# A change to a kernel

A Trainium2 kernel in raw Bass. Each change is traced through the code before it is run; then its result is given, and at the end why.

## The inputs

From the reference program:

~~~python
D_MODEL = 1024
BATCH = 1
SEQ = 512
DEPTH = 1
ATT_HEADS = 8
ATT_HEAD_DIM = 64
IDX_HEADS = 8
IDX_HEAD_DIM = 64
TOPK_MAX = 256
Q_BLOCK = 128
RET_HEADS = 4
RET_HEAD_DIM = 128
RET_CHUNK = 128
ROPE_THETA = 10000.0
ATT_WIDTH = ATT_HEADS * ATT_HEAD_DIM
RET_WIDTH = RET_HEADS * RET_HEAD_DIM
MIX_WIDTH = ATT_WIDTH + RET_WIDTH
IN_SPLITS = (ATT_WIDTH, ATT_WIDTH, ATT_WIDTH, IDX_HEADS * IDX_HEAD_DIM, IDX_HEAD_DIM, IDX_HEADS,
             RET_WIDTH, RET_WIDTH, RET_WIDTH, RET_WIDTH)
IN_WIDTH = sum(IN_SPLITS)
N_GROUPS = 4
EXPERTS_PER_GROUP = 8
N_EXPERTS = N_GROUPS * EXPERTS_PER_GROUP
EXPERT_TOPK = 2
D_EXPERT = 256
N_MOD = 6
EPS = 1e-6
kernel_name = 'hybrid_dsa_retention_hmoe_block'
_drawn_inputs = setup_inputs
def setup_inputs(seed: int = 0) -> dict:
    key = jax.random.key(seed)
    ks = jax.random.split(key, 20)
    f32 = jnp.float32
    nrm = lambda k, shape, s: jax.random.normal(k, shape, f32) * s
    L = DEPTH
    x = jax.random.normal(ks[0], (BATCH, SEQ, D_MODEL), f32)
    c = jax.random.normal(ks[1], (BATCH, D_MODEL), f32)
    positions = (jax.random.randint(ks[2], (BATCH, 1), 0, 1024) + jnp.arange(SEQ)[None, :]).astype(jnp.int32)
    return {
        'x': x,
        'c': c,
        'positions': positions,
        'g_pre_mix': 1.0 + nrm(ks[3], (L, D_MODEL), 0.05),
        'w_ada': nrm(ks[4], (L, D_MODEL, N_MOD * D_MODEL), 0.5 * D_MODEL ** -0.5),
        'b_ada': nrm(ks[5], (L, N_MOD * D_MODEL), 0.02),
        'w_in': nrm(ks[6], (L, D_MODEL, IN_WIDTH), D_MODEL ** -0.5),
        'w_out': nrm(ks[7], (L, MIX_WIDTH, D_MODEL), MIX_WIDTH ** -0.5),
        'g_post_mix': 1.0 + nrm(ks[8], (L, D_MODEL), 0.05),
        'g_pre_ffn': 1.0 + nrm(ks[9], (L, D_MODEL), 0.05),
        'w_group': nrm(ks[10], (L, D_MODEL, N_GROUPS), D_MODEL ** -0.5),
        'b_group': nrm(ks[11], (L, N_GROUPS), 0.01),
        'w_expert': nrm(ks[12], (L, D_MODEL, N_EXPERTS), D_MODEL ** -0.5),
        'b_expert': nrm(ks[13], (L, N_EXPERTS), 0.01),
        'w_gate_exp': nrm(ks[14], (L, N_EXPERTS, D_MODEL, D_EXPERT), D_MODEL ** -0.5),
        'w_up_exp': nrm(ks[15], (L, N_EXPERTS, D_MODEL, D_EXPERT), D_MODEL ** -0.5),
        'w_down_exp': nrm(ks[16], (L, N_EXPERTS, D_EXPERT, D_MODEL), D_EXPERT ** -0.5),
        'g_post_ffn': 1.0 + nrm(ks[17], (L, D_MODEL), 0.05),
    }
def setup_inputs(seed=0):
    import zlib
    import numpy as np
    out = dict(_drawn_inputs(seed))
    spreads = {}
    factors = {'b_group': 3.057, 'b_expert': 2.802, 'g_post_ffn': 3.832}
    for name, (base, spread) in spreads.items():
        noise = np.random.default_rng([zlib.crc32(name.encode()), seed]).standard_normal(out[name].shape)
        drawn = base * np.exp(spread * noise) if base else spread * noise
        out[name] = __import__('jax').numpy.asarray(drawn.astype(out[name].dtype))
    for name, factor in factors.items():
        out[name] = (out[name] * factor).astype(out[name].dtype)
    return out
~~~

## The kernel

This version passes the check below. Parts that the changes do not touch are left out, as marked.

~~~python
from contextlib import ExitStack
import math
import numpy as np
import concourse.bass as bass
from concourse import mybir
P = 128
D = 1024
S = 512
NB = S // P
KD = D // P
HEADS, DH = 8, 64
RHEADS, RDH = 4, 128
TOPK = min(256, S // 4)
NG, EPG = 4, 8
NE = NG * EPG
F = 256
KF = F // P
EPS = 1e-6
NEG = -1.0e30
TAKEN = -3.0e38
IDX_SCALE = (HEADS ** -0.5) * (DH ** -0.5)
ATT_SCALE = DH ** -0.5
MAGIC = 1.5 * 2.0 ** 23
TWO_PI = (6.28125, 0.0019350051879882812, 3.019916050268e-07)
# ... lines 25 to 31 stand in the diff
PAIRED = FIXED + WIDE
UNITS = ([(p, p + 1) for p in range(0, FIXED, 2)] + [(p, p + 1) for p in range(PAIRED, PAIRED + AHEAD, 2)]
         + [(p,) for p in range(FIXED, PAIRED)] + [(p, p + 1) for p in range(PAIRED + AHEAD, NE, 2)])
NU = len(UNITS)
ORDER = [p for places in UNITS for p in places]
POS = {p: n for n, p in enumerate(ORDER)}
UNIT_OF = {p: u for u, places in enumerate(UNITS) for p in places}
SLOT_OF = {p: POS[p] % SLOTS for p in ORDER}
TURN_OF = {p: POS[p] // SLOTS for p in ORDER}
LET_IN = {u: [p for p in ORDER[SLOTS:] if UNIT_OF[ORDER[POS[p] - SLOTS]] == u] for u in range(NU)}
NT = NU + NOV
NOBODY = 8 * S
assert NEARLY <= FIXED and SLOTS <= FIXED
RING = 4
CHUNK = KD * 512
SLOT = KD * F * 2 + KF * D
ALU = mybir.AluOpType
ACT = mybir.ActivationFunctionType
AX = mybir.AxisListType.X
# ... lines 51 to 63 left out
C_ID, C_CAUSAL, C_LT, C_ONES, C_FREQ, C_IOTA = 0, 128, 256, 384, 512, 576
# ... lines 65 to 69 left out
NCONST = C_ZERO + 1
# ... lines 71 to 91 left out
class Plan:
    def __init__(self):
        self.bank, self.before, last = {}, {}, {}
        self.tp, self.sc, self.rope, self.unit, self.scores = {}, {}, {}, {}, 0
        self.v = {}
        def use(name, bank, width=1):
# ... lines 98 to 104 left out
        def score(name, counted=True):
# ... lines 106 to 190 left out
def build(nc, t, out):
    plan = Plan()
    steps = plan.steps
    with ExitStack() as ctx:
        def sb(name, words, dt=F32, parts=P):
            return ctx.enter_context(nc.sbuf_tensor(name, [parts, words], dt))
        def sem(name):
            return ctx.enter_context(nc.semaphore(name))
        psum = ctx.enter_context(nc.psum_tensor("psum", [P, 8 * 512], F32))
        ps = [psum[:, i * 512:(i + 1) * 512] for i in range(8)]
        ring = sb("ring", RING * SLOT)
# ... lines 202 to 209 stand in the diff
        cst = sb("cst", NCONST)
        cosT = sb("cosT", NB * 64)
        sinT = sb("sinT", NB * 64)
        sm = sb("sm", 256)
        rb = sb("rb", 36)
        posi = sb("posi", NB, I32)
        pid_t = sb("pid_t", NT, U32)
        tok_t = sb("tok_t", NT, U32)
        ctl = sb("ctl", NOV + 1 + NE, I32)
        gix = sb("gix", 1, U32)
        six = sb("six", 1, U32)
        x3 = xs[:, :].rearrange("p (b d) -> p b d", b=NB)
        hT3 = hT[:, :].rearrange("p (k t) -> p k t", k=KD)
        ident = cst[:, C_ID:C_ID + P]
        ones = cst[:, C_ONES:C_ONES + P]
# ... lines 225 to 227 left out
        qiT = work[:, 6144:8192].rearrange("p (c t) -> p c t", c=4)
        kiT = work[:, 8192:8704]
        decay = xs[:, 2048:4096].rearrange("p (h t) -> p h t", h=RHEADS)
        xn = work[:, 0:4096].rearrange("p (b d) -> p b d", b=NB)
        accA = work[:, 4096:6144].rearrange("p (m n) -> p m n", m=2)
        ato = work[:, 6144:8192].rearrange("p (b e) -> p b e", b=NB)
        Rsb = work[:, 0:2048].rearrange("p (b e) -> p b e", b=NB)
        def tail(s):
            return ring[:, s * SLOT + CHUNK:(s + 1) * SLOT]
        qrT = tail(0).rearrange("p (c t) -> p c t", c=4)
        krT = tail(1).rearrange("p (c t) -> p c t", c=4)
        vr = tail(2).rearrange("p (b e) -> p b e", b=NB)
        gr = tail(3).rearrange("p (b e) -> p b e", b=NB)
        def chunk(n, cols=512):
# ... lines 242 to 250 stand in the diff
        cc, sc_, cg, cb = cols(0, 8), cols(8, 8), cols(16, 8), cols(24, 16)
        gs1, sh1 = cols(40, 8), cols(48, 8)
        ss1, r1 = cols(56, 4), cols(60, 4)
        posf = cols(64, 4)
# ... lines 255 to 267 left out
        landed = [sem(f"landed{s}") for s in range(RING)]
# ... lines 269 to 272 left out
        half_in = [sem(f"half_in{s}") for s in range(RING)]
# ... lines 274 to 278 left out
        unit_done, tp_done, sc_done, o_done = sem("unit_done"), sem("tp_done"), sem("sc_done"), sem("o_done")
        rope_ab, roped = sem("rope_ab"), sem("roped")
        evac = sem("evac")
# ... lines 282 to 286 left out
        R_ready, ret_ss, ret_sq, ret_ready = sem("R_ready"), sem("ret_ss"), sem("ret_sq"), sem("ret_ready")
# ... lines 288 to 290 left out
        res_ready, res_ss, res_sq = sem("res_ready"), sem("res_ss"), sem("res_sq")
        h2_ready = sem("h2_ready")
        h2_out = [sem("h2_out0"), sem("h2_out1")]
        g_sub, g_exped, d_sub, d_exped = sem("g_sub"), sem("g_exped"), sem("d_sub"), sem("d_exped")
        oh_ready, rank_done, slot_ready, table_done, tok_ready = (
# ... lines 296 to 302 stand in the diff
        xt_mm, xt_ev, ht_mm, ht_ev = sem("xt_mm"), sem("xt_ev"), sem("ht_mm"), sem("ht_ev")
        gu_mm, gu_exp, gu_step, hid_ready = sem("gu_mm"), sem("gu_exp"), sem("gu_step"), sem("hid_ready")
        y_mm, y_evA, y_evV = sem("y_mm"), sem("y_evA"), sem("y_evV")
        y_out = [sem("y_out0"), sem("y_out1")]
# ... lines 307 to 320 left out
        h2_dram = nc.dram_tensor("h2_rows", [S, D], F32, kind="Internal").ap()
        y_dram = nc.dram_tensor("pair_rows", [2 * S, D], F32, kind="Internal").ap()
# ... lines 323 to 336 left out
        def bank(use):
            return ps[plan.bank[use]]
        def read_out(use):
# ... lines 340 to 350 left out
            return {"modA": lambda: (gs_ready, 2),
# ... lines 352 to 358 left out
                    "rank": lambda: (early_ready, 1),
                    "wout": lambda: (mix_n, use[1] + 1)}[kind]()
        def take(pe, use):
            for earlier in plan.before[use]:
                pe.wait_ge(*read_out(earlier))
            return ps[plan.bank[use]]
        def used_up(item):
            kind, what = item
            if kind == "ada":
                return ada_done, what + 1
            if kind == "in":
                return unit_done, plan.unit[("unit", what, NB - 1)] + 1
# ... lines 371 to 377 stand in the diff
        HID = [work[:, 2560 + i * F:2560 + (i + 1) * F] for i in range(2)]
        HT = [work[:, 8192 + i * KF * P:8192 + (i + 1) * KF * P].rearrange("p (i c) -> p i c", i=KF) for i in range(2)]
        XT_BANK, GU_BANK, HT_BANK, Y_BANK = (2, 3), (4, 5), 1, (0, 6, 7)
        YG = [at.rearrange("p (j d) -> p j d", j=2) for at in (work[:, 4 * D:6 * D], work[:, 6 * D:8 * D],
                                                               hT[:, 0:2 * D], hT[:, 2 * D:4 * D])]
        def load_gate_up(sp, e, s, signal):
            w = KD * F
            at = gate_and_up(s)
            sp.dma_start(at[:, 0:w], pick(wg_d, e)).then_inc(signal, 16)
            sp.dma_start(at[:, w:2 * w], pick(wu_d, e)).then_inc(signal, 16)
        def load_down(sp, e, s, signal):
            sp.dma_start(down_rows(s), pick(wd_d, e)).then_inc(signal, 16)
        def pick(ap, e):
            return ap[e, :, :] if isinstance(e, int) else ap[bass.ds(e, 1), :, :].rearrange("a p n -> (a p) n")
        def land(eng, n):
            eng.wait_ge(landed[n % RING], 16 * (n // RING + 1))
        def iT(h, j):
            at = (0, 512, 896, 1152)[j] + (h % 2) * 1280
# ... lines 396 to 398 left out
        def each_overflow(eng, work_on):
            eng.wait_ge(ctl_ready, 1)
            count = eng.value_load(ctl[0:1, NOV:NOV + 1], min_val=0, max_val=NOV)
# ... lines 402 to 404 left out
        RELU = [retbuf[:, i * 512:(i + 1) * 512] for i in range(2)]
        SMX = [xs[:, i * 512:(i + 1) * 512] for i in range(2)]
        PEX = [xs[:, 1024 + i * 512:1536 + i * 512] for i in range(2)]
        PTS = [retbuf[:, 1536 + i * 512:2048 + i * 512] for i in range(2)]
        NH = len(AHEADS)
        MIXN = [work[:, i * D:(i + 1) * D] for i in range(2)]
        H2 = [work[:, i * D:(i + 1) * D] for i in (2, 7)]
        G2 = work[:, 3 * D:4 * D]
        H2T = [work[:, (4 + i) * D:(5 + i) * D].rearrange("p (k t) -> p k t", k=KD) for i in range(2)]
        JUNK = work[:, 6 * D:7 * D]
# ... lines 415 to 421 stand in the diff
        EL, EMAX, ET, EM, O1, EL2, EMAX2, O2 = (rt(512, EPG), rt(544, 1), rt(548, EPG), rt(580, 1), rt(584, EPG),
# ... lines 423 to 449 stand in the diff
            for n, (kind, what) in enumerate(ITEMS):
                s = n % RING
                if n >= RING:
                    sp.wait_ge(*used_up(ITEMS[n - RING]))
                if kind == "ada":
                    cuts = (0, KD // 4, KD // 2, KD) if n == RING - 1 else (0, KD // 2, KD) if n < RING else (0, KD)
# ... lines 456 to 469 left out
            sp.wait_ge(sc_done, plan.sc[("idx",) + IHEADS[-1]] + 1)
            sp.dma_start(w_router[:, :, 0:NG], w_grp).then_inc(router_in, 16)
            sp.dma_start(w_router[:, :, NG:NG + NE], w_exp).then_inc(router_in, 16)
            for e in (0, 3):
                sp.wait_ge(*used_up(LAST_IN[e]))
                load_gate_up(sp, e, e, gu_in[e])
            sp.wait_ge(tp_done, plan.tp[("pt", NH - 1)] + 1)
            sp.wait_ge(it_ready, NB * RHEADS)
            sp.dma_start(x3, t["x"].rearrange("a (b p) d -> (a p) b d", p=P)).then_inc(x_again, 16)
# ... lines 479 to 484 stand in the diff
                load_down(sp, e, e, down_in[e])
            sp.wait_ge(h2_ready, NB)
# ... lines 487 to 492 stand in the diff
                    if place not in named:
                        if len(named) == FIXED:
                            sp.wait_ge(order_ready, 1)
                        named[place] = sp.value_load(ctl[0:1, NOV + 1 + place:NOV + 2 + place], min_val=0,
                                                     max_val=NE - 1)
                    sp.wait_ge(gu_mm, u + 1)
                    load_gate_up(sp, named[place], SLOT_OF[place], gu_in[SLOT_OF[place]])
                for place in LET_IN.get(u - 1, []):
                    sp.wait_ge(y_mm, 2 * u)
                    load_down(sp, named[place], SLOT_OF[place], down_in[SLOT_OF[place]])
            sp.wait_ge(y_mm, 2 * NU)
            def overflow(o):
                sp.wait_ge(ov_go, o + 1)
                e = sp.value_load(ctl[0:1, bass.ds(o, 1)], min_val=0, max_val=NE - 1)
# ... lines 507 to 514 left out
        def _(pe):
# ... lines 516 to 528 left out
            def turn(name, b):
# ... lines 530 to 536 left out
                mm.then_inc(tp_done, 1)
# ... lines 538 to 560 left out
            for b in range(NB):
# ... lines 562 to 564 left out
                for k in range(KD - 2):
                    mm = turn_in(k, b)
                    if b == NB - 1:
                        mm.then_inc(tp_done, 1)
            for k in range(KD - 2, KD):
# ... lines 570 to 572 left out
                mm.then_inc(tp_done, 1)
            def mod(m):
                pe.wait_ge(ada_done, 2 * m + 2)
                for n in range(2):
                    o = take(pe, ("MOD", m, n))
                    pe.matmul(o[:, :], ones, accB[:, n * 512:(n + 1) * 512], start=True, stop=True).then_inc(mod_done, 1)
# ... lines 579 to 602 left out
            def turn_ret(b):
# ... lines 604 to 607 left out
                mm.then_inc(tp_done, 1)
# ... lines 609 to 616 left out
            def att_turn(u):
# ... lines 618 to 622 left out
                mm.then_inc(tp_done, 1)
# ... lines 624 to 634 left out
            def turn_att(b):
# ... lines 636 to 639 left out
                mm.then_inc(tp_done, 1)
# ... lines 641 to 643 left out
            def project():
# ... lines 645 to 659 left out
                def turn_h2(b):
                    pe.wait_ge(h2_ready, b + 1)
                    for q in range(2):
# ... lines 663 to 666 left out
                        mm.then_inc(tp_done, 1)
                def route(b):
                    pe.wait_ge(*brought(("h2", b, 1)))
# ... lines 670 to 683 left out
                for b in range(NB + 1):
# ... lines 685 to 688 left out
                    if b == NB:
                        mod(5)
                        stream(take(pe, ("rank",)), 1)
                    if 1 <= b <= NB:
                        turn_h2(b - 1)
                route(NB - 1)
# ... lines 695 to 703 stand in the diff
                stream(ps[0], 3)
                pe.wait_ge(early_ready, 1)
                o = take(pe, ("early",))
                for n in range(2 * NB):
                    mm = pe.matmul(o[:, 0:FIRST_UNITS], EARLY_IN[:, n, :], EARLY_PAIR[:, :, n], start=(n == 0),
# ... lines 709 to 711 left out
            def late_rows():
                pe.wait_ge(slot_ready, 1)
                o = take(pe, ("table",))
                for n in range(2 * NB):
                    mm = pe.matmul(o[:, 0:2 * NT], IN_ROW[:, n, :], IN_BOTH[:, n, :, :], start=(n == 0),
                                   stop=(n == 2 * NB - 1))
                mm.then_inc(table_done, 1)
            for s in steps:
# ... lines 720 to 734 left out
                    ret_scores(s[1])
                elif s[0] == "reto":
                    ret_values(s[1])
                elif s[0] == "attt":
                    turn_att(s[1])
# ... lines 740 to 750 stand in the diff
            def both(slot):
                return gate_and_up(slot).rearrange("p (m k n) -> p k m n", m=2, k=KD)
            def down_of(slot):
                return down_rows(slot).rearrange("p (i n) -> p i n", i=KF)
            def gate_up(u):
                for place in UNITS[u]:
                    pe.wait_ge(gu_in[SLOT_OF[place]], 32 * (TURN_OF[place] + 1))
# ... lines 758 to 762 left out
                for k in range(KD):
                    for h, place in enumerate(UNITS[u]):
                        rows = slice(h * n, (h + 1) * n)
# ... lines 766 to 776 left out
            def down(u):
                for place in UNITS[u]:
                    pe.wait_ge(down_in[SLOT_OF[place]], 16 * (TURN_OF[place] + 1))
                pe.wait_ge(ht_ev, u + 1)
                r = P // len(UNITS[u])
                for n in range(2):
# ... lines 783 to 786 left out
                    for i in range(KF):
                        for h, place in enumerate(UNITS[u]):
                            rows = slice(h * r, (h + 1) * r)
# ... lines 790 to 804 left out
            def overflow(o):
                pe.wait_ge(ov_x, o * 16 + 16)
                rows = XG[0].rearrange("p (q k) -> p k q", k=KD)
# ... lines 808 to 826 left out
            pe.wait_ge(y_evA, NU)
            pe.wait_ge(y_evV, NU)
            each_overflow(pe, overflow)
        @block.scalar
        def _(act):
# ... lines 832 to 847 left out
            a.activation(r1, ss1, ACT.Sqrt, bias=eps, scale=1.0 / D).then_inc(x_sq, 1)
# ... lines 849 to 851 left out
            def bring(use, dst):
                act.wait_ge(tp_done, plan.tp[use] + 1)
# ... lines 854 to 859 left out
            for k in range(0, KD, 2):
                act.wait_ge(tp_done, k + 1)
# ... lines 862 to 864 left out
            a.activation(sinT[:, :], sinT[:, :], ACT.Sin).then_inc(trig_ready, 1)
            a.activation(cosT[:, :], cosT[:, :], ACT.Sin).then_inc(trig_ready, 1)
            act.dma_start(G1, prow(t["g_post_mix"], D)).then_inc(post_in, 16)
            act.dma_start(S2, prow(t["g_pre_ffn"], D)).then_inc(post_in, 16)
            act.dma_start(rb[:, 0:NG], prow(t["b_group"], NG)).then_inc(post_in, 16)
            act.dma_start(rb[:, NG:NG + NE], prow(t["b_expert"], NE)).then_inc(post_in, 16)
            into = {"qi": qiT, "qr": qrT, "kr": krT, "ka": kaT, "qa": qaT}
            for s in steps:
                if s in plan.v:
                    name, b = s[1:]
                    act.wait_ge(unit_done, plan.unit[s] + 1)
                    a.activation((vr if name == "vr" else va)[:, b, :], bank(s)[:, :], ACT.Copy).then_inc(v_ready, 1)
                elif s[0] == "unit" and s[1] == "gr":
                    act.wait_ge(unit_done, plan.unit[s] + 1)
                    a.activation(gr[:, s[2], :], bank(s)[:, :], ACT.Exp, scale=-1.0).then_inc(g_exp, 1)
# ... lines 880 to 885 left out
                elif s[0] == "idx":
                    b, h = s[1:]
                    i, n = IHEADS.index((b, h)), (b + 1) * P
                    act.wait_ge(sc_done, plan.sc[s] + 1)
                    if i >= 2:
                        act.wait_ge(relu_used, i - 1)
                    a.activation(RELU[i % 2][:, 0:n], bank(s)[:, 0:n], ACT.Relu).then_inc(relu_ready, 1)
                elif s[0] == "att":
# ... lines 894 to 897 left out
                    if u >= 2:
                        act.wait_ge(tp_done, plan.tp[("pt", u - 2)] + 1)
# ... lines 900 to 906 left out
                elif s[0] == "attt":
                    if s[1] == 0:
                        act.wait_ge(unit_done, len(plan.unit))
                    bring(s, hT3[:, 0:4, s[1] * P:(s[1] + 1) * P])
                elif s[0] == "reto":
                    h = s[1]
                    if h == 0:
                        act.wait_ge(sc_done, plan.sc[("att", NH - 1)] + 1)
                        act.dma_start(G2, prow(t["g_post_ffn"], D)).then_inc(g2_in, 16)
                    act.wait_ge(o_done, NH + h + 1)
                    a.activation(Rsb[:, :, h * RDH:(h + 1) * RDH],
                                 bank(s)[:, :].rearrange("p (b e) -> p b e", b=NB), ACT.Copy).then_inc(R_ready, 1)
                elif s[0] == "RETN":
                    act.wait_ge(ret_ss, RHEADS)
# ... lines 921 to 923 left out
                elif s[0] == "OUT":
                    for b in range(NB + 1):
                        if b < NB:
                            w = plan.bank[("wout", b)] * 512
                            act.wait_ge(wout_done, b + 1)
                            a.activation(JUNK, psum[:, w:w + D], ACT.Square, accum_out=ssm[:, b:b + 1]).then_inc(mix_ss, 1)
                            act.wait_ge(mix_ss, b + 1)
                            a.activation(rm[:, b:b + 1], ssm[:, b:b + 1], ACT.Sqrt, bias=eps,
                                         scale=1.0 / D).then_inc(mix_sq, 1)
# ... lines 933 to 937 left out
                        if b < NB:
# ... lines 939 to 941 left out
                            a.activation(r2[:, b:b + 1], ss2[:, b:b + 1], ACT.Sqrt, bias=eps,
                                         scale=1.0 / D).then_inc(res_sq, 1)
# ... lines 944 to 947 left out
            def turned(u):
                if u >= 2:
                    act.wait_ge(gu_mm, u - 1)
                for q in range(2):
                    act.wait_ge(xt_mm, 2 * u + 1 + q)
                    a.activation(XT[u % 2][:, 4 * q:4 * q + 4, :],
                                 ps[XT_BANK[q]][:, :].rearrange("p (k c) -> p k c", k=4), ACT.Copy).then_inc(xt_ev, 1)
            def gated(u):
# ... lines 956 to 958 left out
                a.activation(EG[u % 2], ps[GU_BANK[u % 2]][:, 0:F], ACT.Exp, scale=-1.0).then_inc(gu_exp, 1)
# ... lines 960 to 965 left out
            def downed(u):
# ... lines 967 to 971 left out
                a.activation(YO[u % 2][:, 0:512], ps[Y_BANK[(2 * u) % 3]][:, :], ACT.Identity, bias=zero,
                             scale=row_wt[:, u:u + 1]).then_inc(y_evA, 1)
# ... lines 974 to 983 left out
            def overflow(o):
# ... lines 985 to 990 left out
                a.activation(EG[0], ps[4][:, 0:F], ACT.Exp, scale=-1.0).then_inc(ov_exp, 1)
                act.wait_ge(ov_ht, o + 1)
                a.activation(HT[0].rearrange("p i c -> p (i c)"), ps[HT_BANK][:, 0:KF * P], ACT.Copy).then_inc(ov_htev, 1)
# ... lines 994 to 996 left out
            act.wait_ge(y_out[0], 16 * (NU // 2))
# ... lines 998 to 1001 left out
            rows = y_dram.rearrange("(b p j) d -> b p j d", b=NB, j=2)
            for b in range(NB):
                act.dma_start(YG[b], rows[b]).then_inc(y_back[b], 16)
            for b in range(NB):
# ... lines 1006 to 1008 left out
                a.activation(yr[:, b:b + 1], yss[:, b:b + 1], ACT.Sqrt, bias=eps, scale=1.0 / D).then_inc(y_sq, 1)
        @block.vector
        def _(dve):
            v = nc.vector
            chained = [0]
            def link(ins):
                chained[0] += 1
                ins.then_inc(v_chain, 1)
                dve.wait_ge(v_chain, chained[0])
# ... lines 1018 to 1050 left out
            def angles():
# ... lines 1052 to 1064 left out
                v.tensor_scalar(cosT[:, :], cosT[:, :], math.pi / 2, None, ALU.add).then_inc(ang_ready, 1)
# ... lines 1066 to 1079 left out
            for k in range(1, KD, 2):
                dve.wait_ge(tp_done, k + 1)
# ... lines 1082 to 1084 left out
            def rotate(s):
# ... lines 1086 to 1089 left out
                dve.wait_ge(unit_done, plan.unit[s] + 1)
# ... lines 1091 to 1103 left out
            def mask_of(b):
                at = (None, 0, 256, 640)[b]
# ... lines 1106 to 1119 left out
            def first_best(x, best, marks, least, numbers, n, chosen):
                link(v.tensor_reduce(best.rearrange("p b n -> p (b n)"), x, AX, ALU.max))
# ... lines 1122 to 1124 left out
                link(v.tensor_reduce(least.rearrange("p b n -> p (b n)"), marks, AX, ALU.min))
                link(v.tensor_tensor(chosen, marks, least.to_broadcast([P, NB, n]), ALU.is_equal))
            def routing():
                def numbers(n):
                    return cst[:, C_IOTA:C_IOTA + n].unsqueeze(1).to_broadcast([P, NB, n])
                def flat(x):
                    return x.rearrange("p b n -> p (b n)")
                dve.wait_ge(router_done, NB)
                relay(v.tensor_tensor(LG, bank(("router",))[:, 0:144].rearrange("p (b n) -> p b n", b=NB),
# ... lines 1134 to 1145 stand in the diff
                v.tensor_tensor(flat(DSUB), flat(EMAX2), flat(EMAX), ALU.subtract).then_inc(d_sub, 1)
                for b in range(NB):
                    for oh, o in ((OH1, O1), (OH2, O2)):
                        last = v.tensor_tensor(oh[:, b, :].rearrange("p (g e) -> p g e", g=NG),
                                               SG[:, b, :].unsqueeze(2).to_broadcast([P, NG, EPG]),
                                               o[:, b, :].unsqueeze(1).to_broadcast([P, NG, EPG]), ALU.mult)
                link(last)
                v.tensor_tensor(CUM[:, 0, :], OH1[:, 0, :], OH2[:, 0, :], ALU.add)
                relay(v.tensor_tensor(OH, OH1, OH2, ALU.add), oh_ready, 1)
                for b in range(1, NB):
                    ins = v.tensor_tensor(CUM[:, b, :], CUM[:, b - 1, :], OH[:, b, :], ALU.add)
                    if b < NB - 1:
# ... lines 1158 to 1164 stand in the diff
                                            op0=ALU.is_lt, op1=ALU.mult))
                link(v.tensor_tensor(EARLY_MUL, BOTH[:, :, :, 0:NEARLY],
                                     EARLY_AT.unsqueeze(1).to_broadcast([P, 2, NB, NEARLY]), ALU.mult))
                link(v.tensor_reduce(EARLY_POS, EARLY_MUL.rearrange("p j b e -> p (j b) e"), AX, ALU.add))
                link(v.tensor_scalar(SECOND, EARLY_POS, float(P), None, ALU.is_gt))
                v.tensor_tensor(EARLY_PAIR[:, 1, :].rearrange("p (j b) -> p j b", j=2),
                                SECOND.rearrange("p (j b) -> p j b", j=2),
                                cst[:, C_PAIR:C_PAIR + 2 * NB].rearrange("p (b j) -> p j b", j=2), ALU.mult)
                link(v.scalar_tensor_tensor(out=EARLY_ROW, in0=SECOND, scalar=float(-P), in1=EARLY_POS, op0=ALU.mult,
                                            op1=ALU.add))
                v.tensor_tensor(EARLY_PAIR[:, 0, :].rearrange("p (j b) -> p j b", j=2),
                                cst[:, C_PAIR:C_PAIR + 2 * NB].rearrange("p (b j) -> p j b", j=2),
                                EARLY_PAIR[:, 1, :].rearrange("p (j b) -> p j b", j=2), ALU.subtract)
                v.tensor_tensor(EARLY_IN, EARLY_ROW.unsqueeze(2).to_broadcast([P, 2 * NB, P]),
# ... lines 1179 to 1199 left out
                v.tensor_scalar(ctl[:, NOV + 1:NOV + 1 + NE], WHOLE, float(NE - 1), None, ALU.add).then_inc(order_ready, 1)
# ... lines 1201 to 1247 left out
                v.tensor_tensor(IN_TILE, IN_TILE, cst[:, C_PAIR:C_PAIR + 2 * NB].unsqueeze(2).to_broadcast(
                    [P, 2 * NB, NT]), ALU.mult).then_inc(slot_ready, 1)
# ... lines 1250 to 1254 left out
                v.tensor_copy(ctl[:, NOV:NOV + 1], BINC[:, NE - 1:NE]).then_inc(ctl_ready, 1)
                dve.wait_ge(table_done, 1)
                v.tensor_copy(row_wt, bank(("table",))[:, NT:2 * NT]).then_inc(wt_ready, 1)
# ... lines 1258 to 1261 left out
            for s in steps:
# ... lines 1263 to 1288 left out
                elif s[0] == "att":
# ... lines 1290 to 1292 left out
                    dve.wait_ge(sc_done, plan.sc[s] + 1)
# ... lines 1294 to 1314 left out
                elif s[0] == "ret":
# ... lines 1316 to 1322 left out
                    for j in range(NB):
                        n = S - j * P
                        dve.wait_ge(sc_done, plan.sc[("ret", h, j)] + 1)
                        v.tensor_tensor(iT(h, j), bank(("ret", h, j))[:, 0:n], decay[:, h, 0:n],
                                        ALU.mult).then_inc(it_ready, 1)
                elif s[0] == "reto":
                    h = s[1]
                    if h == 0:
                        dve.wait_ge(roped, len(plan.rope))
# ... lines 1332 to 1371 left out
                elif s[0] == "OUT":
                    for b in range(NB):
# ... lines 1374 to 1382 left out
                        dve.wait_ge(res_sq, b + 1)
                        link(v.reciprocal(ss2[:, b:b + 1], r2[:, b:b + 1]))
                        if b >= 2:
                            dve.wait_ge(tp_done, plan.tp[("h2", b - 2, 1)] + 1)
                            dve.wait_ge(h2_out[b % 2], 16)
# ... lines 1388 to 1392 left out
                    for n in range(2):
                        c = slice(n * 512, (n + 1) * 512)
                        v.tensor_tensor(G2[:, c], bank(("MOD", 5, n))[:, :], G2[:, c], ALU.mult).then_inc(mod_ready, 1)
                    routing()
            def gate(u):
# ... lines 1398 to 1403 left out
                v.tensor_tensor(e, g[:, 0:F], e, ALU.mult).then_inc(gu_step, 1)
                dve.wait_ge(gu_step, 3 * u + 3)
                v.tensor_tensor(HID[u % 2], g[:, F:2 * F], e, ALU.mult).then_inc(hid_ready, 1)
# ... lines 1407 to 1418 left out
            def overflow(o):
# ... lines 1420 to 1424 left out
                v.tensor_tensor(EG[0], ps[4][:, 0:F], EG[0], ALU.mult).then_inc(ov_step, 1)
                dve.wait_ge(ov_step, o * 3 + 3)
                v.tensor_tensor(HID[0], ps[4][:, F:2 * F], EG[0], ALU.mult).then_inc(ov_hid, 1)
# ... lines 1428 to 1430 left out
            dve.wait_ge(y_out[0], 16 * (NU // 2))
# ... lines 1432 to 1454 left out
        def _(pool):
            g = nc.gpsimd
            def rotate(s):
# ... lines 1458 to 1461 left out
                at = 1024 + (r % 2) * 512
                pool.wait_ge(rope_ab, r + 1)
                if r >= 2:
                    pool.wait_ge(tp_done, plan.tp[turns[r - 2]] + 1)
# ... lines 1466 to 1476 left out
            turns = [("turn",) + s[1:] for s in plan.rope]
            g.memset(accB, 0.0).then_inc(accB_clear, 1)
            bias(2)
            for s in steps:
                if s in plan.rope:
# ... lines 1482 to 1484 left out
            for b in range(NB):
                pool.wait_ge(h2_ready, b + 1)
                pool.dma_start(h2_dram[b * P:(b + 1) * P, :], H2[b % 2]).then_inc(h2_out[b % 2], 16)
            pool.wait_ge(h2_out[0], 16 * (NB // 2))
            pool.wait_ge(h2_out[1], 16 * (NB // 2))
# ... lines 1490 to 1514 stand in the diff
            pool.sem_inc(ov_go, 1)
            def overflow(o):
                pool.wait_ge(ov_go, o + 1)
                g.tensor_copy(gix[:, :], tok_t[:, bass.ds(o + NU, 1)]).then_inc(ov_ix, 1)
                g.tensor_copy(six[:, :], pid_t[:, bass.ds(o + NU, 1)]).then_inc(ov_ix, 1)
                g.tensor_copy(over_wt, row_wt[:, bass.ds(o + NU, 1)]).then_inc(ov_ix, 1)
                pool.wait_ge(ov_ix, o * 3 + 3)
                pool.sem_inc(pool_steps, 1)
                g.indirect_dma_start(out=XG[0], out_offset=None, in_=h2_dram,
                                     in_offset=bass.IndirectOffsetOnAxis(ap=gix[:, 0:1], axis=0),
                                     bounds_check=token_bound, oob_is_err=False).then_inc(ov_x, 16)
# ... lines 1526 to 1528 left out
                g.indirect_dma_start(out=y_dram, out_offset=bass.IndirectOffsetOnAxis(ap=six[:, 0:1], axis=0),
                                     in_=YO[0], in_offset=None, bounds_check=pair_bound,
                                     oob_is_err=False).then_inc(ov_out, 16)
# ... lines 1532 to 1537 left out
def kernel(**inputs):
# ... lines 1539 to 1541 left out
    cst, decay = shape_constants()
    given = {name: np.ascontiguousarray(inputs[name]) for name in INPUTS}
    given.update(cst=cst, decay=decay)
# ... lines 1545 to 1552 left out
~~~

## The check

Each version is built for the chip and then run in the instruction-level simulator with its race detector on. The run must end, and the outputs must be finite and agree with the reference within bounds. A version can fail by a data race, a semaphore race, a deadlock, NaN or inf, wrong values, a read of memory that it has not written, or a refusal by the build. The simulator fills memory that was never written with NaN and refuses most reads of bytes that still belong to an earlier tile.

## Change 1, to the kernel above

~~~diff
--- before.py
+++ after.py
@@ -25,7 +25,8 @@
 HALF = P // 2
 NOV = 2 * S // HALF
 FIXED, WIDE = 6, 4
-SLOTS = 5
+SLOTS = 6
+GATHERS = 2
 FIRST_UNITS = 2
 NEARLY = FIRST_UNITS * 2
 AHEAD = 8
@@ -202,8 +203,8 @@
         xs = sb("xs", NB * D)
         hT = sb("hT", KD * S)
         work = sb("work", 4 * 2048 + 512)
-        retbuf = sb("retbuf", 2560)
-        ropebuf = sb("ropebuf", 2048)
+        both_bufs = sb("both_bufs", 2048 + 2560)
+        ropebuf, retbuf = both_bufs[:, 0:2048], both_bufs[:, 2048:4608]
         rows = sb("rows", 4 * D)
         accB, G1, S2, T2 = (rows[:, i * D:(i + 1) * D] for i in range(4))
         score = sb("score", P * (2 + 3 + 4))
@@ -242,9 +243,13 @@
             s = n % RING
             return ring[:, s * SLOT:s * SLOT + KD * cols].rearrange("p (k n) -> p k n", k=KD)
         def gate_and_up(s):
-            return ring[:, s * SLOT:s * SLOT + 2 * KD * F] if s < RING else rows[:, :]
+            if s < RING:
+                return ring[:, s * SLOT:s * SLOT + 2 * KD * F]
+            return rows[:, :] if s == RING else both_bufs[:, 0:2 * KD * F]
         def down_rows(s):
-            return ring[:, s * SLOT + 2 * KD * F:(s + 1) * SLOT] if s < RING else hT[:, KD * S // 2:KD * S // 2 + KF * D]
+            if s < RING:
+                return ring[:, s * SLOT + 2 * KD * F:(s + 1) * SLOT]
+            return hT[:, KD * S // 2:KD * S // 2 + KF * D] if s == RING else work[:, 6 * D:8 * D]
         w_router = work[:, 8192:8192 + KD * (NG + NE)].rearrange("p (k n) -> p k n", k=KD)
         def cols(at, n):
             return sm[:, at:at + n]
@@ -296,7 +301,7 @@
             sem("oh_ready"), sem("rank_done"), sem("slot_ready"), sem("table_done"), sem("tok_ready"))
         early_ready, early_done, early_tok = sem("early_ready"), sem("early_done"), sem("early_tok")
         router_done = sem("router_done")
-        xg_in = [sem(f"xg_in{i}") for i in range(RING)]
+        xg_in = [sem(f"xg_in{i}") for i in range(GATHERS)]
         gu_in = [sem(f"gu_in{i}") for i in range(SLOTS)]
         down_in = [sem(f"down_in{i}") for i in range(SLOTS)]
         router_in = sem("router_in")
@@ -371,7 +376,7 @@
             return wout_done, NB
         def brought(use):
             return evac, plan.tp[use] + 1 - KD
-        XG = [work[:, (4 + i) * D:(5 + i) * D] for i in range(RING)]
+        XG = [work[:, (4 + i) * D:(5 + i) * D] for i in range(GATHERS)]
         XT = [hT[:, i * KD * P:(i + 1) * KD * P].rearrange("p (k c) -> p k c", k=KD) for i in range(2)]
         YO = [work[:, i * D:(i + 1) * D] for i in range(2)]
         EG = [work[:, 2048 + i * F:2048 + (i + 1) * F] for i in range(2)]
@@ -415,7 +420,9 @@
         JUNK2 = work[:, 0:D]
         out_blocks = out.rearrange("a (b p) d -> (a b) p d", p=P)
         def rt(at, n):
-            return retbuf[:, at:at + NB * n].rearrange("p (b n) -> p b n", b=NB)
+            return score[:, at:at + NB * n].rearrange("p (b n) -> p b n", b=NB)
+        def spare(at, n):
+            return retbuf[:, 2048 + at:2048 + at + n]
         LG, GMAX, GSUBV, GEXV, GSUM, GTOP = rt(0, 36), rt(144, 1), rt(152, NG), rt(168, NG), rt(184, 1), rt(188, 1)
         GT, GM, SG = rt(192, NG), rt(208, 1), rt(212, NG)
         OH = rt(256, NE)
@@ -423,27 +430,26 @@
                                                 rt(616, EPG), rt(648, 1), rt(652, EPG))
         DSUB, P2, WT = rt(684, 1), rt(688, 1), rt(692, 1)
         OH1, OH2, RANK = rt(704, NE), rt(832, NE), rt(960, NE)
-        CNT, OV, BINC, BEX = (retbuf[:, 1088:1120], retbuf[:, 1248:1280], retbuf[:, 1280:1312], retbuf[:, 1312:1344])
-        MFL, TMP = rt(1120, NE), rt(1600, NE)
-        KEY, PLACE, ROOM, FIRST = (retbuf[:, 1472 + i * NE:1472 + (i + 1) * NE] for i in range(4))
-        LATE, BIG, SHIFT, ORDV, EXC = (retbuf[:, 2288 + i * NE:2288 + (i + 1) * NE] for i in range(5))
-        TILE, ROW = (retbuf[:, at:at + 2 * NB].rearrange("p (b j) -> p b j", b=NB) for at in (1728, 1736))
-        WHERE = retbuf[:, 1744:1744 + 2 * NB].rearrange("p (b j) -> p b j", b=NB)
-        OVC = retbuf[:, 1760:1760 + NOV * NE].rearrange("p (o e) -> p o e", o=NOV)
-        EO = retbuf[:, 2448:2448 + NOV]
-        BEATS = ropebuf[:, 0:NE * NE].rearrange("p (e f) -> p e f", e=NE)
-        IN_ROW = ropebuf[:, 0:2 * NB * P].rearrange("p (n c) -> p n c", n=2 * NB)
-        IN_BOTH = ropebuf[:, 1024:1024 + 4 * NB * NT].rearrange("p (n w t) -> p n w t", n=2 * NB, w=2)
+        CNT = score[:, 1088:1120]
+        MFL, TMP = (cosT[:, i * P:(i + 1) * P].rearrange("p (b n) -> p b n", b=NB) for i in range(2))
+        KEY, PLACE, ROOM, FIRST = (sinT[:, i * NE:(i + 1) * NE] for i in range(4))
+        LATE, BIG, SHIFT, ORDV, EXC, OV, BINC, BEX = (spare(i * NE, NE) for i in range(8))
+        TILE, ROW, WHERE = (spare(256 + i * 2 * NB, 2 * NB).rearrange("p (b j) -> p b j", b=NB) for i in range(3))
+        EARLY_POS, SECOND, EARLY_ROW = (spare(280 + i * 2 * NB, 2 * NB) for i in range(3))
+        EO = spare(304, NOV)
+        OVC = score[:, 384:384 + NOV * NE].rearrange("p (o e) -> p o e", o=NOV)
+        BEATS = work[:, 0:NE * NE].rearrange("p (e f) -> p e f", e=NE)
+        IN_ROW = work[:, 0:2 * NB * P].rearrange("p (n c) -> p n c", n=2 * NB)
+        IN_BOTH = work[:, 1024:1024 + 4 * NB * NT].rearrange("p (n w t) -> p n w t", n=2 * NB, w=2)
         IN_TILE, IN_WT = IN_BOTH[:, :, 0, :], IN_BOTH[:, :, 1, :]
-        row_wt = retbuf[:, 1408:1408 + NT]
-        CUM = retbuf[:, 1344:1472].rearrange("p (b n) -> p b n", b=NB)
-        BOTH = retbuf[:, 704:960].rearrange("p (j b e) -> p j b e", j=2, b=NB)
-        RANK_AT, EARLY_AT = rt(2464, NEARLY), rt(2480, NEARLY)
-        EARLY_MUL = retbuf[:, 2496:2528].rearrange("p (j b e) -> p j b e", j=2, b=NB)
-        EARLY_POS, SECOND, EARLY_ROW = (retbuf[:, 2528 + i * 2 * NB:2536 + i * 2 * NB] for i in range(3))
-        EARLY_PAIR = retbuf[:, 228:244].rearrange("p (t n) -> p t n", t=2)
-        EARLY_IN = ropebuf[:, 1024:2048].rearrange("p (n c) -> p n c", n=2 * NB)
-        SORTED, WHOLE = (retbuf[:, 1344 + i * NE:1376 + i * NE] for i in range(2))
+        row_wt = sinT[:, 192:192 + NT]
+        CUM = sinT[:, 128:256].rearrange("p (b n) -> p b n", b=NB)
+        BOTH = score[:, 704:960].rearrange("p (j b e) -> p j b e", j=2, b=NB)
+        RANK_AT, EARLY_AT = (spare(at, NB * NEARLY).rearrange("p (b n) -> p b n", b=NB) for at in (320, 336))
+        EARLY_MUL = spare(352, 2 * NB * NEARLY).rearrange("p (j b e) -> p j b e", j=2, b=NB)
+        EARLY_PAIR = score[:, 228:244].rearrange("p (t n) -> p t n", t=2)
+        EARLY_IN = work[:, 1024:2048].rearrange("p (n c) -> p n c", n=2 * NB)
+        SORTED, WHOLE = (sinT[:, 128 + i * NE:128 + (i + 1) * NE] for i in range(2))
         @block.sync
         def _(sp):
             sp.dma_start(cst[:, :], t["cst"]).then_inc(cst_in, 16)
@@ -479,6 +485,8 @@
             sp.wait_ge(ret_ready, NB)
             for e in (0, 3):
                 load_down(sp, e, e, down_in[e])
+            sp.wait_ge(ret_ss, RHEADS)
+            load_gate_up(sp, RING + 1, RING + 1, gu_in[RING + 1])
             for e in (1, 2):
                 sp.wait_ge(*used_up(LAST_IN[e]))
                 load_gate_up(sp, e, e, gu_in[e])
@@ -487,6 +495,9 @@
             sp.wait_ge(mod_done, 8)
             load_gate_up(sp, RING, RING, gu_in[RING])
             load_down(sp, RING, RING, down_in[RING])
+            sp.wait_ge(h2_out[1], 16 * (NB // 2))
+            sp.wait_ge(res_sq, NB)
+            load_down(sp, RING + 1, RING + 1, down_in[RING + 1])
             named = {p: p for p in range(FIXED)}
             for u in range(NU + 1):
                 for place in LET_IN.get(u, []):
@@ -695,9 +706,9 @@
                 stream(bank(("rank",)), 6)
                 pe.wait_ge(oh_ready, 1)
                 o = take(pe, ("rank",))
-                pe.matmul(o[:, 0:NB * NE], cst[:, C_LT:C_LT + P], retbuf[:, 256:384], start=True, stop=False)
+                pe.matmul(o[:, 0:NB * NE], cst[:, C_LT:C_LT + P], score[:, 256:384], start=True, stop=False)
                 pe.wait_ge(oh_ready, 2)
-                pe.matmul(o[:, NE:NB * NE], ones, retbuf[:, 1344:1344 + (NB - 1) * NE], start=False, stop=True)
+                pe.matmul(o[:, NE:NB * NE], ones, sinT[:, 128:128 + (NB - 1) * NE], start=False, stop=True)
                 pe.matmul(o[:, NB * NE:(NB + 1) * NE], ones, CUM[:, NB - 1, :], start=True,
                           stop=True).then_inc(rank_done, 1)
                 pe.wait_ge(mix_n, NB)
@@ -740,11 +751,11 @@
                 elif s[0] == "OUT":
                     project()
             def turn_x(u):
-                pe.wait_ge(xg_in[u % RING], 16 * (u // RING + 1))
+                pe.wait_ge(xg_in[u % GATHERS], 16 * (u // GATHERS + 1))
                 for q in range(2):
                     if u >= 1:
                         pe.wait_ge(xt_ev, 2 * u - 1 + q)
-                    v = XG[u % RING].rearrange("p (q k) -> p k q", k=KD)
+                    v = XG[u % GATHERS].rearrange("p (q k) -> p k q", k=KD)
                     for c in range(4):
                         mm = pe.transpose(ps[XT_BANK[q]][:, c * P:(c + 1) * P], v[:, 4 * q + c, :], ident)
                     mm.then_inc(xt_mm, 1)
@@ -1134,12 +1145,12 @@
                                       rb[:, :].unsqueeze(1).to_broadcast([P, NB, NG + NE]), ALU.add), lg_ready, 1)
                 first_best(LG[:, :, 0:NG], GMAX, GT, GM, numbers(NG), NG, SG)
                 v.tensor_tensor(GSUBV, LG[:, :, 0:NG], GMAX.to_broadcast([P, NB, NG]), ALU.subtract).then_inc(g_sub, 1)
-                prod = retbuf[:, 384:512].rearrange("p (b e g) -> p b e g", b=NB, e=EPG)
+                prod = score[:, 384:512].rearrange("p (b e g) -> p b e g", b=NB, e=EPG)
                 for b in range(NB):
                     last = v.tensor_tensor(prod[:, b, :, :], LG[:, b, NG:].rearrange("p (g e) -> p e g", g=NG),
                                            SG[:, b, :].unsqueeze(1).to_broadcast([P, EPG, NG]), ALU.mult)
                 link(last)
-                link(v.tensor_reduce(flat(EL), retbuf[:, 384:512].rearrange("p (q g) -> p q g", g=NG), AX, ALU.add))
+                link(v.tensor_reduce(flat(EL), score[:, 384:512].rearrange("p (q g) -> p q g", g=NG), AX, ALU.add))
                 first_best(EL, EMAX, ET, EM, numbers(EPG), EPG, O1)
                 link(v.scalar_tensor_tensor(out=EL2, in0=O1, scalar=NEG, in1=EL, op0=ALU.mult, op1=ALU.add))
                 first_best(EL2, EMAX2, ET, EM, numbers(EPG), EPG, O2)
@@ -1158,7 +1169,7 @@
                         link(ins)
                 ins.then_inc(oh_ready, 1)
                 dve.wait_ge(rank_done, 1)
-                link(v.tensor_copy(retbuf[:, 960:1120], bank(("rank",))[:, 0:(NB + 1) * NE]))
+                link(v.tensor_copy(score[:, 960:1120], bank(("rank",))[:, 0:(NB + 1) * NE]))
                 link(v.tensor_tensor(RANK_AT, RANK[:, :, 0:NEARLY],
                                      cst[:, C_FIX:C_FIX + NEARLY].unsqueeze(1).to_broadcast([P, NB, NEARLY]), ALU.add))
                 link(v.scalar_tensor_tensor(out=EARLY_AT, in0=RANK[:, :, 0:NEARLY], scalar=float(HALF), in1=RANK_AT,
@@ -1490,25 +1501,25 @@
             pool.wait_ge(early_tok, 1)
             token_bound, pair_bound = g.to_reg(S - 1), g.to_reg(2 * S - 1)
             def gather(u):
-                if u >= RING:
-                    pool.wait_ge(xt_mm, 2 * (u - RING) + 2)
-                    pool.wait_ge(xg_in[u % RING], 16 * (u // RING))
-                g.indirect_dma_start(out=XG[u % RING], out_offset=None, in_=h2_dram,
+                if u >= GATHERS:
+                    pool.wait_ge(xt_mm, 2 * (u - GATHERS) + 2)
+                    pool.wait_ge(xg_in[u % GATHERS], 16 * (u // GATHERS))
+                g.indirect_dma_start(out=XG[u % GATHERS], out_offset=None, in_=h2_dram,
                                      in_offset=bass.IndirectOffsetOnAxis(ap=tok_t[:, u:u + 1], axis=0),
-                                     bounds_check=token_bound, oob_is_err=False).then_inc(xg_in[u % RING], 16)
+                                     bounds_check=token_bound, oob_is_err=False).then_inc(xg_in[u % GATHERS], 16)
             def scatter(u):
                 pool.wait_ge(y_evA, u + 1)
                 pool.wait_ge(y_evV, u + 1)
                 g.indirect_dma_start(out=y_dram, out_offset=bass.IndirectOffsetOnAxis(ap=pid_t[:, u:u + 1], axis=0),
                                      in_=YO[u % 2], in_offset=None, bounds_check=pair_bound,
                                      oob_is_err=False).then_inc(y_out[u % 2], 16)
-            for u in range(RING):
+            for u in range(GATHERS + 1):
                 if u == FIRST_UNITS:
                     pool.wait_ge(tok_ready, 1)
                 gather(u)
             for u in range(NU):
-                if u + RING < NU:
-                    gather(u + RING)
+                if u + GATHERS + 1 < NU:
+                    gather(u + GATHERS + 1)
                 scatter(u)
             pool.wait_ge(y_out[0], 16 * (NU // 2))
             pool.wait_ge(y_out[1], 16 * (NU // 2))
~~~

### Trace

1. Hunks in order.
 - Constants: `SLOTS` 5 to 6, new `GATHERS = 2`.
 - `ropebuf` and `retbuf` become views of `both_bufs` (0:2048 and 2048:4608).
 - `gate_and_up(5)` is `both_bufs[:, 0:4096]`; `down_rows(5)` is `work[:, 6144:8192]`.
 - `xg_in` and `XG` shrink to two entries.
 - `rt` moves to `score`; `spare` is the last 512 words of `retbuf`; router scratch moves to `cosT`, `sinT`, `work`, `score` and `spare`.
 - SP gains a load of slot 5's gate/up after `ret_ss`, and of its down after `h2_out[1]` and `res_sq`.
 - The rank matmuls, `prod` and the rank copy follow their buffers.
 - `turn_x` and the pool's gather loop go modulo `GATHERS`.

2. Constants. `UNITS` is 3 fixed pairs, 4 ahead pairs, 4 singles and 7 last pairs, so NU = 18, NOV = 16 and NT = 34. `SLOTS <= FIXED` is 6 <= 6. Places 0 to 5 take slots 0 to 5 at turn 0, so place 5 needs `gu_in[5]` at 32 and `down_in[5]` at 16. The two new SP calls give exactly those. `LET_IN` uses `ORDER[6:]`, and its first entry, place 10, reuses slot 0 after unit 0. These counts agree.

3. Buffer sizes. `both_bufs` is 2048 + 2560 words, the old total. Slot 5's gate/up needs 2*8*256 = 4096 words, ending where `spare` begins (`retbuf[2048]` is `both_bufs[4096]`). The largest `spare` end is 352 + 32 = 384 of 512. Down needs 2*1024 = 2048 words, and 6144:8192 fits.

4. Does the gate/up load land on live `ropebuf` or `retbuf` data? SP first passes `ret_ready` at NB and `ret_ss` at `RHEADS`. `ret_ready` follows the retention results in `Rsb`, each copied after `o_done`, so the PE has finished with the scores in `iT`. DVE has waited `roped` in full by "reto". RELU and PTS belong to the earlier attention steps. On the printed lines this load is behind its readers.

5. Router scratch in `score`: `rt(960, NE)` plus `CNT` ends at 1120, of 1152 words. `EARLY_PAIR` at 228:244 lies after `SG` (212:228) and before `OH` (256). The rank copy writes 960:1120, which is RANK and CNT together. `OVC` at 384:896 covers `WT` and most of `BOTH`; its writing lines are left out, so whether it follows their last reads cannot be settled.

6. Router scratch in `sinT`: `CUM` is 128:256; the matmul reads 128:224 and `CUM[3]` at 224:256. `SORTED` and `WHOLE` (128:192) follow the rank. `row_wt` is 192:226, written after `table_done`. The rotations that read `sinT` and `cosT` ended before `roped` was satisfied.

7. Router scratch in `work`: `BEATS` and `IN_ROW` are 0:1024, `EARLY_IN` 1024:2048, and `IN_BOTH` is 16*34 = 544 words, 1024:1568. These overlie `MIXN` and later `YO`. Can `YO[0]` be written while the table matmul reads `IN_ROW`? The `downed` activation scales by `row_wt`, which DVE writes after `table_done`; its own wait line is left out, and `wt_ready` is the semaphore made for it. `H2[0]` (2048:3072) is not touched.

8. Gathers: the first loop runs u = 0, 1, 2. Gather 2 waits `xt_mm` >= 2, the transposes of unit 0, and `xg_in[0]` >= 16. Then at u = 0 gather 3 waits `xt_mm` >= 4 and `xg_in[1]` >= 16; at u = 8 gather 11 waits `xt_mm` >= 20 and `xg_in[1]` >= 80; at u = 14 gather 17 waits `xt_mm` >= 34. `turn_x(17)` waits `xg_in[1]` >= 144, and 9 gathers give 144. Gather 3 sits before scatter 0, but `turn_x(1)` needs only gather 1 and `xt_ev`, so no cycle appears in the printed lines. Each semaphore has one gather in flight.

9. Slot 5's down load writes `work[:, 6144:8192]`. Who used those words last? `JUNK` is 6144:7168 and `H2[1]`, from `H2 = [... for i in (2, 7)]`, is 7168:8192. For `JUNK`, ACT's residual Square precedes the Sqrt that raises `res_sq`, and the load waits `res_sq` >= 4. That half is closed.

10. `H2[1]` holds block 1 and then block 3. DVE writes it and raises `h2_ready`. Two readers follow. One is the pool's `dma_start(h2_dram[...], H2[b % 2]).then_inc(h2_out[b % 2], 16)`; for b = 1, 3 this reaches 32, which the new wait covers. The other is PE's `turn_h2(b)`, which waits `h2_ready` >= b + 1 and transposes the block, ending in `mm.then_inc(tp_done, 1)`.

11. Is `turn_h2(3)` ordered before the load? Block 1 is: before writing block 3 DVE waits `tp_done` for `("h2", 1, 1)`. For block 3, SP's waits are `h2_ready` >= 4, `mod_done` >= 8, `h2_out[1]` >= 32 and `res_sq` >= 4. `h2_ready` starts both readers rather than ending either. `h2_out[1]` ends only the pool DMA, which itself waits for `h2_ready` alone.

12. Could `mod_done` stand in for it? In `project`, at b = NB, PE issues `mod(5)`, then `stream(take(pe, ("rank",)), 1)`, then `turn_h2(3)`. `mod_done` increments come from `mod`, the last before the transposes, so reaching 8 says nothing about them. `res_sq` 4 precedes `h2_ready` 4. The two loads SP places between are DMAs it does not wait for.

13. Did an older line cover this? Formerly these words were next written by gathers into `XG[2]` and `XG[3]`, after `early_tok`, which depends on routing of block 3's transposed rows. The new load sits ahead of the `order_ready` wait and lacks that chain. So the DMA may write `H2[1]` while PE reads it: a write after a read in SBUF with no semaphore path. The Trainium skill's overview says engines run in parallel and synchronize only through semaphores.

14. Remaining place: the end phase fills `YG` in `work` 4D to 8D over slot 5's down rows, behind ACT's waits on `y_out`, which follow the evacuation of each unit's down products.

15. Weighing: space, counts and gather semaphores hold, with `OVC` unsettled. The one open edge is `load_down(sp, RING + 1, RING + 1, ...)` against `turn_h2(3)` on `work[:, 7168:8192]`. In time the transposes will often finish before the pool's DMA does, yet nothing enforces it, and an ordering-based detector should report it. The forecast is a data race there.

Verdict before the run: it fails with a data race (chance of passing: 24 in 100).

### Result

The version failed with a data race.

~~~text
RaceCondition: Single-core race (core 0)
WRITE(work) without proper synchronization with prior op READ(work) which is PE instruction #865, but this WRITE is only synchronized with PE instructions through #863. The current op is SDMA packets on HWDGE queue of SP (qSPDynamicHW) engines 0,1,2,3,4,5,6,7,8,9,10,11,12,13,14,15 (#51 on engine 0).
Prior Instruction I-1942 :  PE Matmult wait:S[evac]>=69 out=[dt.float32@psum_set+1024:[[4096, 128], [1, 128]]] in=[dt.float32@cst_set:[[751, 128], [1, 128]], dt.float32@work_set+7168:[[8704, 128], [8, 128]]] start_tensor_calc=True stop_tensor_calc=True is_transpose=True tile_size=(128, 128) tile_position=(0, 0) 
Current Instruction I-136 :  SP DMACopy wait:S[res_sq]>=4 out=[dt.float32@work_set+6144:[[8704, 128], [1, 2048]]] in=[dt.float32@in_w_down_exp_set+1310720:[[2048, 128], [1, 2048]]] queue=qSPDynamicHW mode=Copy oob_is_err=True cce_op=AluOpType.bypass single_packet=False ant_dge_precooked=True  update:S[down_in5]+=16
~~~

## Trying a fix

Step 11 found it: the WRITE is `load_down(sp, RING + 1, RING + 1, ...)` into `work` from 6144, the unordered READ is PE #865 at 7168, block 3 in `H2[1]`. The repair owes SP a `tp_done` wait covering both halves of `turn_h2(3)`.

~~~diff
--- before.py
+++ after.py
@@ -497,4 +497,5 @@
             load_down(sp, RING, RING, down_in[RING])
             sp.wait_ge(h2_out[1], 16 * (NB // 2))
+            sp.wait_ge(tp_done, plan.tp[("h2", NB - 1, 1)] + 1)
             sp.wait_ge(res_sq, NB)
             load_down(sp, RING + 1, RING + 1, down_in[RING + 1])
~~~

The key ("h2", 3, 1) counts the second half of block 3, and PE raises `tp_done` in order, so both halves are covered. `turn_h2(3)` follows `mod(5)`, which SP already awaited through `mod_done`, and needs no later SP load on the printed lines, so a deadlock is unlikely. What remains is a fault hidden by the first stop: the unprinted writes of `OVC`, or the moved scratch in `work` under `YO`. These weigh less than the closed edge. Chance of passing: 82 in 100.

The patched version passed the check.

The run confirms that the added `tp_done` wait closes the reported race and that no deadlock or hidden fault follows in the simulator; the patched version was not run on a chip. The patch cures the fault. It gives up only the overlap of slot 5's down load with block 3's transposes, which for `work[:, 7168:8192]` was the fault. The forecast's claim that `mod_done` already covers `mod(5)` rests on left-out calls of `mod`.

## Why change 1 failed

It comes from the message and from the Trainium skill's overview, which calls unsynced concurrent access to memory a real hazard. Before the change, gathers 2 and 3 were the next writes to `work[:, 6144:8192]`, and both stood behind `early_tok` and `tok_ready`. Without that order a chip could transpose down weights in place of `h2` (not run).

The trace in hindsight. The forecast was right. Steps 10 to 12 decided it, and the message confirms the pair of step 13. One number is false: step 8 says "gather 17 waits `xt_mm` >= 34", but `2 * (u - GATHERS) + 2` gives 2 * 15 + 2 = 32. The slip does not touch the verdict. Step 4 leans on the left-out increments of `ret_ready` and `ret_ss`, step 9 on the left-out residual Square, and step 14 on a left-out wait. Step 15's "will often finish before" is a guess. The doubts on `OVC`, the slot 5 gate and up load, and `row_wt` are settled for the simulator by the patched version, which adds only one wait.

To carry over. A semaphore that starts the readers, or ends only one of two, does not order the write.
